# Line-length tidying of a hybrid attention and PEER kernel: semaphore declarations, the gelu multiply helper, and host-side weight packing and argument tables

A Trainium2 kernel in raw Bass, reviewed for correctness before it was run.

## The reference

~~~python
import math
import jax, jax.numpy as jnp
from jax import lax
import numpy as np
D_MODEL = 1024
BATCH = 1
SEQ = 256
DEPTH = 1
HEAD_DIM = 64
N_HEADS_DIL = 8
N_HEADS_SB = 8
D_DIL = N_HEADS_DIL * HEAD_DIM
D_SB = N_HEADS_SB * HEAD_DIM
D_MIX = D_DIL + D_SB
DIL_PATTERNS = ((128, 1), (512, 4), (2048, 16))
Q_BLOCK = 128
ROPE_THETA = 500000.0
ROPE_DIM = HEAD_DIM // 4
N_MEM = 256
MEM_HEADS = 4
MEM_HEAD_DIM = 128
D_MEM_ATTN = MEM_HEADS * MEM_HEAD_DIM
PEER_HEADS = 8
PEER_NKEYS = 128
PEER_N_EXPERTS = PEER_NKEYS * PEER_NKEYS
PEER_DKEY = 256
PEER_TOPK = 16
PEER_TOKEN_BLOCK = 128
EPS = 1e-6
POS_OFFSET_MAX = 1024
kernel_name = "hybrid_dilated_stickbreaking_peer_block"
def rmsnorm(x, g):
    xf = x.astype(jnp.float32)
    y = xf * lax.rsqrt(jnp.mean(xf * xf, axis=-1, keepdims=True) + EPS)
    return (y * g.astype(jnp.float32)).astype(x.dtype)
def partial_rope(x, positions):
    inv_freq = ROPE_THETA ** (-jnp.arange(0, ROPE_DIM, 2, dtype=jnp.float32) / ROPE_DIM)
    ang = positions.astype(jnp.float32)[:, None, :, None] * inv_freq
    cos, sin = jnp.cos(ang), jnp.sin(ang)
    xf = x.astype(jnp.float32)
    x1 = xf[..., :ROPE_DIM // 2]
    x2 = xf[..., ROPE_DIM // 2:ROPE_DIM]
    out = jnp.concatenate([x1 * cos - x2 * sin, x2 * cos + x1 * sin, xf[..., ROPE_DIM:]], axis=-1)
    return out.astype(x.dtype)
def split_heads(t, n_heads, head_dim):
    b, s, _ = t.shape
    return t.reshape(b, s, n_heads, head_dim).transpose(0, 2, 1, 3)
def merge_heads(t):
    b, h, s, d = t.shape
    return t.transpose(0, 2, 1, 3).reshape(b, s, h * d)
def dilated_window_attention(q, k, v):
    b, h, s, dh = q.shape
    scale = dh ** -0.5
    n_blocks = s // Q_BLOCK
    def block(i):
        start = i * Q_BLOCK
        qb = lax.dynamic_slice_in_dim(q, start, Q_BLOCK, axis=2)
        t = start + jnp.arange(Q_BLOCK)
        outs, lses = [], []
        for window, dilation in DIL_PATTERNS:
            n_k = window // dilation + 1
            idx = t[:, None] - dilation * jnp.arange(n_k)[None, :]
            valid = idx >= 0
            idx = jnp.maximum(idx, 0)
            kg = jnp.take(k, idx, axis=2)
            vg = jnp.take(v, idx, axis=2)
            sc = jnp.einsum('bhqd,bhqjd->bhqj', qb, kg).astype(jnp.float32) * scale
            sc = jnp.where(valid, sc, -jnp.inf)
            m = jnp.max(sc, axis=-1, keepdims=True)
            p = jnp.exp(sc - m)
            den = jnp.sum(p, axis=-1, keepdims=True)
            o = jnp.einsum('bhqj,bhqjd->bhqd', p, vg.astype(jnp.float32)) / den
            outs.append(o)
            lses.append(m + jnp.log(den))
        lse = jnp.concatenate(lses, axis=-1)
        w = jax.nn.softmax(lse, axis=-1)
        o = jnp.einsum('bhqp,bhqpd->bhqd', w, jnp.stack(outs, axis=-2))
        return o.astype(q.dtype)
    out = lax.map(block, jnp.arange(n_blocks))
    return jnp.moveaxis(out, 0, 2).reshape(b, h, s, dh)
def stick_breaking_attention(q, k, v):
    b, h, s, dh = q.shape
    scale = dh ** -0.5
    n_blocks = s // Q_BLOCK
    key_pos = jnp.arange(s)
    vf = v.astype(jnp.float32)
    def block(i):
        start = i * Q_BLOCK
        qb = lax.dynamic_slice_in_dim(q, start, Q_BLOCK, axis=2)
        t = start + jnp.arange(Q_BLOCK)
        z = jnp.einsum('bhqd,bhkd->bhqk', qb, k).astype(jnp.float32) * scale
        causal = key_pos[None, :] < t[:, None]
        log_1m = jnp.where(causal, jax.nn.log_sigmoid(-z), 0.0)
        after = lax.cumsum(log_1m, axis=3, reverse=True) - log_1m
        a = jnp.where(causal, jnp.exp(jax.nn.log_sigmoid(z) + after), 0.0)
        o = jnp.einsum('bhqk,bhkd->bhqd', a, vf)
        return o.astype(q.dtype)
    out = lax.map(block, jnp.arange(n_blocks))
    return jnp.moveaxis(out, 0, 2).reshape(b, h, s, dh)
def memory_cross_attention(h_n, mem_n, w_q, w_kv, g_q, g_k, w_o):
    q = split_heads(h_n @ w_q, MEM_HEADS, MEM_HEAD_DIM)
    kv = mem_n @ w_kv
    k = split_heads(kv[..., :D_MEM_ATTN], MEM_HEADS, MEM_HEAD_DIM)
    v = split_heads(kv[..., D_MEM_ATTN:], MEM_HEADS, MEM_HEAD_DIM)
    q = rmsnorm(q, g_q)
    k = rmsnorm(k, g_k)
    sc = jnp.einsum('bhsd,bhmd->bhsm', q, k).astype(jnp.float32) * (MEM_HEAD_DIM ** -0.5)
    p = jax.nn.softmax(sc, axis=-1)
    o = jnp.einsum('bhsm,bhmd->bhsd', p, v.astype(jnp.float32)).astype(h_n.dtype)
    return merge_heads(o) @ w_o
def peer_ffn(x_n, w_q, sub_keys, u, v):
    b, s, d = x_n.shape
    n_blocks = (b * s) // PEER_TOKEN_BLOCK
    xb = x_n.reshape(n_blocks, PEER_TOKEN_BLOCK, d)
    def block(xc):
        q = (xc @ w_q).reshape(PEER_TOKEN_BLOCK, PEER_HEADS, 2, PEER_DKEY // 2)
        sc = jnp.einsum('thpc,hpnc->thpn', q, sub_keys).astype(jnp.float32)
        top_s, top_i = lax.top_k(sc, PEER_TOPK)
        cand_s = top_s[:, :, 0, :, None] + top_s[:, :, 1, None, :]
        cand_i = top_i[:, :, 0, :, None] * PEER_NKEYS + top_i[:, :, 1, None, :]
        cand_s = cand_s.reshape(PEER_TOKEN_BLOCK, PEER_HEADS, PEER_TOPK * PEER_TOPK)
        cand_i = cand_i.reshape(PEER_TOKEN_BLOCK, PEER_HEADS, PEER_TOPK * PEER_TOPK)
        best_s, best_pos = lax.top_k(cand_s, PEER_TOPK)
        experts = jnp.take_along_axis(cand_i, best_pos, axis=-1)
        g = jax.nn.softmax(best_s, axis=-1)
        ue = jnp.take(u, experts, axis=0)
        ve = jnp.take(v, experts, axis=0)
        act = jax.nn.gelu(jnp.einsum('td,thkd->thk', xc, ue).astype(jnp.float32), approximate=False)
        y = jnp.einsum('thk,thkd->td', (g * act).astype(ve.dtype), ve)
        return y
    y = lax.map(block, xb)
    return y.reshape(b, s, d)
def setup_inputs(seed: int = 0) -> dict:
    key = jax.random.key(seed)
    ks = jax.random.split(key, 24)
    f32 = jnp.float32
    def nrm(k, shape, scale):
        return jax.random.normal(k, shape, f32) * scale
    def gain(k, shape):
        return 1.0 + 0.02 * jax.random.normal(k, shape, f32)
    x = jax.random.normal(ks[0], (BATCH, SEQ, D_MODEL), f32)
    mem = jax.random.normal(ks[1], (BATCH, N_MEM, D_MODEL), f32)
    offset = jax.random.randint(ks[2], (BATCH, 1), 0, POS_OFFSET_MAX, dtype=jnp.int32)
    positions = (offset + jnp.arange(SEQ, dtype=jnp.int32)[None, :]).astype(jnp.int32)
    return {
        "x": x,
        "mem": mem,
        "positions": positions,
        "norm_mix_g": gain(ks[3], (DEPTH, D_MODEL)),
        "w_in": nrm(ks[4], (DEPTH, D_MODEL, 3 * D_MIX), D_MODEL ** -0.5),
        "qnorm_g_dil": gain(ks[5], (DEPTH, HEAD_DIM)),
        "knorm_g_dil": gain(ks[6], (DEPTH, HEAD_DIM)),
        "out_norm_g_dil": gain(ks[7], (DEPTH, D_DIL)),
        "out_norm_g_sb": gain(ks[8], (DEPTH, D_SB)),
        "w_out": nrm(ks[9], (DEPTH, D_MIX, D_MODEL), D_MIX ** -0.5),
        "norm_mem_g": gain(ks[10], (DEPTH, D_MODEL)),
        "norm_memtok_g": gain(ks[11], (DEPTH, D_MODEL)),
        "w_q_mem": nrm(ks[12], (DEPTH, D_MODEL, D_MEM_ATTN), D_MODEL ** -0.5),
        "w_kv_mem": nrm(ks[13], (DEPTH, D_MODEL, 2 * D_MEM_ATTN), D_MODEL ** -0.5),
        "qnorm_g_mem": gain(ks[14], (DEPTH, MEM_HEAD_DIM)),
        "knorm_g_mem": gain(ks[15], (DEPTH, MEM_HEAD_DIM)),
        "w_o_mem": nrm(ks[16], (DEPTH, D_MEM_ATTN, D_MODEL), D_MEM_ATTN ** -0.5),
        "norm_ffn_g": gain(ks[17], (DEPTH, D_MODEL)),
        "w_q_peer": nrm(ks[18], (DEPTH, D_MODEL, PEER_HEADS * PEER_DKEY), D_MODEL ** -0.5),
        "peer_sub_keys": nrm(ks[19], (DEPTH, PEER_HEADS, 2, PEER_NKEYS, PEER_DKEY // 2), (PEER_DKEY // 2) ** -0.5),
        "peer_u": nrm(ks[20], (DEPTH, PEER_N_EXPERTS, D_MODEL), D_MODEL ** -0.5),
        "peer_v": nrm(ks[21], (DEPTH, PEER_N_EXPERTS, D_MODEL), 0.25),
    }
def reference(x, mem, positions, norm_mix_g, w_in, qnorm_g_dil, knorm_g_dil, out_norm_g_dil,
              out_norm_g_sb, w_out, norm_mem_g, norm_memtok_g, w_q_mem, w_kv_mem, qnorm_g_mem,
              knorm_g_mem, w_o_mem, norm_ffn_g, w_q_peer, peer_sub_keys, peer_u, peer_v):
    h = x
    for l in range(DEPTH):
        h_n = rmsnorm(h, norm_mix_g[l])
        proj = h_n @ w_in[l]
        q_a = proj[..., 0 * D_DIL:1 * D_DIL]
        k_a = proj[..., 1 * D_DIL:2 * D_DIL]
        v_a = proj[..., 2 * D_DIL:3 * D_DIL]
        off = 3 * D_DIL
        q_b = proj[..., off + 0 * D_SB:off + 1 * D_SB]
        k_b = proj[..., off + 1 * D_SB:off + 2 * D_SB]
        v_b = proj[..., off + 2 * D_SB:off + 3 * D_SB]
        qa = partial_rope(rmsnorm(split_heads(q_a, N_HEADS_DIL, HEAD_DIM), qnorm_g_dil[l]), positions)
        ka = partial_rope(rmsnorm(split_heads(k_a, N_HEADS_DIL, HEAD_DIM), knorm_g_dil[l]), positions)
        va = split_heads(v_a, N_HEADS_DIL, HEAD_DIM)
        o_a = merge_heads(dilated_window_attention(qa, ka, va))
        qb = split_heads(q_b, N_HEADS_SB, HEAD_DIM)
        kb = split_heads(k_b, N_HEADS_SB, HEAD_DIM)
        vb = split_heads(v_b, N_HEADS_SB, HEAD_DIM)
        o_b = merge_heads(stick_breaking_attention(qb, kb, vb))
        mixed = jnp.concatenate([rmsnorm(o_a, out_norm_g_dil[l]), rmsnorm(o_b, out_norm_g_sb[l])], axis=-1)
        h = h + mixed @ w_out[l]
        h_n = rmsnorm(h, norm_mem_g[l])
        mem_n = rmsnorm(mem, norm_memtok_g[l])
        h = h + memory_cross_attention(h_n, mem_n, w_q_mem[l], w_kv_mem[l], qnorm_g_mem[l],
                                       knorm_g_mem[l], w_o_mem[l])
        h_n = rmsnorm(h, norm_ffn_g[l])
        h = h + peer_ffn(h_n, w_q_peer[l], peer_sub_keys[l], peer_u[l], peer_v[l])
    return h
_drawn_inputs = setup_inputs
def setup_inputs(seed=0):
    import zlib
    import numpy as np
    out = dict(_drawn_inputs(seed))
    spreads = {}
    factors = {'qnorm_g_dil': 4.009,
     'knorm_g_dil': 4.029,
     'out_norm_g_dil': 4.088,
     'out_norm_g_sb': 4.352,
     'norm_mem_g': 8.0,
     'norm_memtok_g': 8.0,
     'qnorm_g_mem': 8.0,
     'knorm_g_mem': 8.0,
     'norm_ffn_g': 30.22}
    for name, (base, spread) in spreads.items():
        noise = np.random.default_rng([zlib.crc32(name.encode()), seed]).standard_normal(out[name].shape)
        drawn = base * np.exp(spread * noise) if base else spread * noise
        out[name] = __import__('jax').numpy.asarray(drawn.astype(out[name].dtype))
    for name, factor in factors.items():
        out[name] = (out[name] * factor).astype(out[name].dtype)
    return out
~~~

## The kernel before

This version passed the check below.

Parts that the change does not touch are left out, as marked.

~~~python
from contextlib import ExitStack
import numpy as np
import concourse.bass as bass
import concourse.mybir as mybir
F32 = mybir.dt.float32
F32R = mybir.dt.float32r
I32 = mybir.dt.int32
U32 = mybir.dt.uint32
ALU = mybir.AluOpType
ACT = mybir.ActivationFunctionType
AX = mybir.AxisListType.X
P = 128
D = 1024
SEQ = 256
NT = SEQ // P
KD = D // P
HD = 64
NH = 8
ROPE = HD // 4
HALF = ROPE // 2
MH, MHD = 4, 128
PH, TOPK = 8, 16
NKEY = 128
NBLK = 2 * PH
EPS = 1e-6
CAND = [TOPK // (a + 1) for a in range(TOPK)]
NCAND = sum(CAND)
TAPS = (128, 512, 2048), (1, 4, 16)
WSLOTS = 5
WHALF = 2048
HI_SLOTS = 4
(Q_B, K_B, Q_A, K_A, V_B, V_A, K_MEM, OUT0, OUT1, Q_MEM, V_MEM, O_MEM, PEER0) = range(13)
PEER_UNITS = 4
KEYS_HALF = 2 * (PEER0 + PEER_UNITS)
(X_ROWS, MEM_ROWS, MIXED_ROWS, QUERY_ROWS, FFN_ROWS) = range(5)
GROUPS = NKEY // 4
TOP_PAIRS = (4, 3, 3, 3, 3)
BEST_PAIRS = (2, 3, 3)
MATCH_ROUNDS = 4
G_CAND = len(TOP_PAIRS)
G_MATCH = G_CAND + len(BEST_PAIRS)
G_GATES = G_MATCH + 3 * MATCH_ROUNDS
G_BUILD = G_GATES + 1
QUADS = SEQ // 4
PAIRS = (GROUPS - 1 - G_BUILD) // 2
PLACES = [p for p in range(16) if p % 4 != 3]
assert 2 * sum(TOP_PAIRS) == NT * NBLK and 2 * sum(BEST_PAIRS) == NT * PH == 4 * MATCH_ROUNDS
assert G_BUILD + 2 * PAIRS + 1 == GROUPS and PAIRS * len(PLACES) + 4 == QUADS
LOWEST = -3.0e38
MASKED = -1.0e30
TWO_PI_PARTS = (6.28125, 0.0019340515136718750, float(2 * np.pi - 6.28125 - 0.0019340515136718750))
MAGIC = 1.5 * 2.0 ** 23
PI_SAFE = 3.1415925
# ... lines 54 to 60 left out
def hybrid_layer(nc, x, mem, pos, weights, row_gains, cols, head_gains, u_t, v_t, out, h_kept, gelu_kept):
    inv_freq = np.float32(500000.0) ** (-np.arange(0, ROPE, 2, dtype=np.float32) / np.float32(ROPE))
    with ExitStack() as ctx:
        def sb(name, shape, dt=F32):
            return ctx.enter_context(nc.sbuf_tensor(name, shape, dt))
        def sem(name):
            return ctx.enter_context(nc.semaphore(name))
        def room_twice(name, shape, parts):
            typed, end = [], 0
            with ExitStack() as room:
                for part, first, n in parts:
                    if first > end:
                        room.enter_context(nc.sbuf_tensor(f"before_{part}", [P, first - end], F32))
                    typed.append(room.enter_context(nc.sbuf_tensor(part, [P, n], F32R)))
# ... lines 75 to 129 left out
        h_room = h[:].rearrange("p t n -> p (t n)")
        gelus = h_room[:, 0:1024].rearrange("p (s t) -> p s t", s=4)
        hot_i = [part[:, n * 512:(n + 1) * 512].rearrange("p (q n) -> p q n", q=4)
                 for part in (h_room[:, 1024:2048], tmp[:, 4096:5120]) for n in range(2)]
        hot_j, (hot_j_parts,) = room_twice("hot_j", [P, 4, 4, P], [("hot_j_parts", 0, WHALF)])
        h_back = hot_j[:].rearrange("p b q n -> p (b q n)")
        first_gelus = h_back.rearrange("p (g s t) -> p g s t", g=2, s=4)
        route_t = tmp[:, 5376:6144].rearrange("p (n t) -> p n t", n=3)
        part_hi = sb("part_hi", [P, 4, 512], F32R)
        part_lo = sb("part_lo", [P, 4, 512], F32R)
        x_hi = sb("x_hi", [P, KD, SEQ], F32R)
        x_lo = sb("x_lo", [P, KD, SEQ], F32R)
        v_hi = [part_hi, x_hi[:].rearrange("p (m k) t -> p m (k t)", m=4)]
        v_lo = [part_lo, x_lo[:].rearrange("p (m k) t -> p m (k t)", m=4)]
        acts_room, (acts_split,) = room_twice("acts_room", [P, 4, SEQ], [("acts_split", 0, 4 * SEQ)])
        a_hi, a_lo = (acts_split[:, w * 2 * SEQ:(w + 1) * 2 * SEQ].rearrange("p (b t) -> p b t", b=2) for w in range(2))
        gain_row = [gain_row0, acts_room[:].rearrange("p b t -> p (b t)")]
        hi_slots = [part_hi[:], part_lo[:], hot_j_parts[:].rearrange("p (k n) -> p k n", k=4),
                    hi_slot[:].rearrange("p (k n) -> p k n", k=4)]
        ident = sb("ident", [P, P])
        iota_key = sb("iota_key", [P, P])
        iota_cand = sb("iota_cand", [P, NCAND])
        gain = sb("gain", [P, 2])
        posi = sb("posi", [P, NT], I32)
        posf = sb("posf", [P, NT])
        freq = sb("freq", [P, HALF])
        cossin = sb("cossin", [P, 2, NT, HALF])
        one = sb("one", [P, 1])
        stat = sb("stat", [P, 5, 32])
        ps = ctx.enter_context(nc.psum_tensor("ps", [P, 8, 512], F32))
        def bank(b, n=1):
            return ps[:, b:b + n, :].rearrange("p b n -> p (b n)")
        loaded_x = [sem(f"loaded_x{t}") for t in range(NT)]
        loaded_mem, loaded_c = sem("loaded_mem"), sem("loaded_c")
        gain_loaded = [sem("gain_loaded0"), sem("gain_loaded1")]
        w_loaded = [sem(f"w_loaded{s}") for s in range(WSLOTS)]
        w_hi_ready, w_lo_ready = sem("w_hi_ready"), sem("w_lo_ready")
        w_used = sem("w_used")
        ident_ready, masks_ready = sem("ident_ready"), sem("masks_ready")
        pool_step, one_ready = sem("pool_step"), sem("one_ready")
        sumsq, mean_ready, root_ready = sem("sumsq"), sem("mean_ready"), sem("root_ready")
        rows_normed, x_psum = sem("rows_normed"), sem("x_psum")
        x_hi_ready, x_lo_ready = sem("x_hi_ready"), sem("x_lo_ready")
        b_taken = [sem(f"b_taken{t}") for t in range(NT)]
        a_mixed, out_projected, h_ready = sem("a_mixed"), sem("out_projected"), sem("h_ready")
        taken = [sem(f"taken{u}") for u in range(PEER0 + PEER_UNITS)]
        qk_normed, at_psum, q_at_ready, k_at_ready = sem("qk_normed"), sem("at_psum"), sem("q_at_ready"), sem("k_at_ready")
        a_scores, a_max, a_exp, a_weighted, a_turned, a_out = (
            sem("a_scores"), sem("a_max"), sem("a_exp"), sem("a_weighted"), sem("a_turned"), sem("a_out"))
        a_prob_t = sem("a_prob_t")
        b_scores, b_log, b_soft, b_soft_masked, b_summed, b_stick, b_stick_masked, b_out = (
            sem("b_scores"), sem("b_log"), sem("b_soft"), sem("b_soft_masked"), sem("b_summed"),
            sem("b_stick"), sem("b_stick_masked"), sem("b_out"))
        b_evens = sem("b_evens")
        mk_normed, mk_psum, mk_ready = sem("mk_normed"), sem("mk_psum"), sem("mk_ready")
        mq_projected, mq_taken = sem("mq_projected"), sem("mq_taken")
        mq_psum, mq_ready = sem("mq_psum"), sem("mq_ready")
        m_scores, m_max, m_exp, m_weighted, m_turned, m_out, m_out_hi, m_out_lo, o_projected = (
            sem("m_scores"), sem("m_max"), sem("m_exp"), sem("m_weighted"), sem("m_turned"),
            sem("m_out"), sem("m_out_hi"), sem("m_out_lo"), sem("o_projected"))
        m_prob_t = [sem(f"m_prob_t{t}") for t in range(NT)]
        angles, sines = sem("angles"), sem("sines")
        key_scores, key_scores_taken = sem("key_scores"), sem("key_scores_taken")
        best_centred, gates_exp = sem("best_centred"), sem("gates_exp")
        routed, route_psum, route_ready = sem("routed"), sem("route_psum"), sem("route_ready")
        raw_loaded = [sem(f"raw_loaded{s}") for s in range(4)]
        part_hi_ready, part_lo_ready, part_used = sem("part_hi_ready"), sem("part_lo_ready"), sem("part_used")
        gelu_done = sem("gelu_done")
        hots_ready, gated = sem("hots_ready"), sem("gated")
        g_done, g_taken, acts_ready = sem("g_done"), sem("g_taken"), sem("acts_ready")
        h_stored, h_back_loaded = sem("h_stored"), sem("h_back_loaded")
        gelu_stored = [sem(f"gelu_stored{s}") for s in range(4)]
        first_gelus_loaded = [sem("first_gelus_loaded0"), sem("first_gelus_loaded1")]
        gelu_loaded = [sem(f"gelu_loaded{s}") for s in range(4)]
        a_hi_ready, a_lo_ready = sem("a_hi_ready"), sem("a_lo_ready")
        top_step, best_step, match_step = sem("top_step"), sem("best_step"), sem("match_step")
        out_ready, stored = sem("out_ready"), sem("stored")
        dve_step, act_step = sem("dve_step"), sem("act_step")
        block = ctx.enter_context(nc.Block())
        G_QM, G_KM = 0, 1
        rows1, rows2 = (part[:, 0:2048].rearrange("p (t n) -> p t n", t=NT) for part in (t1, t2))
        ROWS = rows1, rows2, mixed, rows1, rows1
        o_hi, o_lo = mem_hi, mem_lo
        X_PARTS = (x_hi, x_lo), (mem_hi, mem_lo), (x_hi, x_lo), (x_hi, x_lo), (x_hi, x_lo)
        def hi_of(n):
            return hi_slots[n % HI_SLOTS]
        def lo_of(n):
            return ring_lo[n % WSLOTS][:].rearrange("p (k n) -> p k n", k=4)
        def hi_free(n):
            return max(n - HI_SLOTS + 1, 0)
        @block.sync
        def _(sp):
            def load_weights(first, last):
                for n in range(first, last + 1):
                    if n >= WSLOTS:
                        sp.wait_ge(w_used, n - WSLOTS + 1)
                    sp.dma_start(ring[n % WSLOTS], weights[n]).then_inc(w_loaded[n % WSLOTS], 16)
            def load_gain(i):
                if i >= 2:
                    sp.wait_ge(rows_normed, 2 * (i - 1))
                sp.dma_start(gain_row[i % 2], row_gains[i:i + 1].partition_broadcast(P)).then_inc(gain_loaded[i % 2], 16)
            sp.dma_start(h[:, 0, :], x[0:P]).then_inc(loaded_x[0], 16)
            load_gain(X_ROWS)
            sp.dma_start(h[:, 1, :], x[P:SEQ]).then_inc(loaded_x[1], 16)
            load_weights(0, 1)
            sp.dma_start(rows2, mem.rearrange("(t p) n -> p t n", p=P)).then_inc(loaded_mem, 16)
            load_gain(MEM_ROWS)
            load_weights(2, 3)
            sp.dma_start(gain[:], cols).then_inc(loaded_c, 16)
            sp.dma_start(hgain, head_gains.partition_broadcast(P)).then_inc(loaded_c, 16)
            sp.dma_start(posi[:], pos).then_inc(loaded_c, 16)
            load_weights(4, 9)
            load_gain(MIXED_ROWS)
# ... lines 243 to 256 left out
            def store_gelu(i, s):
                sp.wait_ge(gelu_done, i + 1)
                sp.dma_start(gelu_kept[i], gelus[:, s, :]).then_inc(gelu_stored[s], 16)
            def load_first_gelus(g):
                for s in range(4):
                    sp.wait_ge(gelu_stored[s], 16 * (g + 1))
                sp.dma_start(first_gelus[:, g], gelu_kept[4 * g:4 * g + 4].rearrange(
                    "s p t -> p s t")).then_inc(first_gelus_loaded[g], 16)
            for g in (1, 2):
                for s in range(4):
                    load(u_t, g, s, g * 4 + s)
                    if g * 4 + s >= 6:
                        store_gelu(g * 4 + s - 6, (s + 2) % 4)
            with sp.Fori(3, GROUPS) as g:
                for s in range(4):
                    load(u_t, g, s, g * 4 + s)
                    store_gelu(g * 4 + (s - 6), (s + 2) % 4)
            for s in range(4):
                load(v_t, GROUPS, s, s)
                store_gelu(NKEY + s - 6, (s + 2) % 4)
                if s == 1:
                    sp.wait_ge(g_done, QUADS)
                    load_first_gelus(0)
            for s in range(4):
                if s >= 2:
                    store_gelu(NKEY - 4 + s, s)
                load(v_t, GROUPS + 1, s, s + 4)
                if s == 1:
                    load_first_gelus(1)
            for s in range(4):
                sp.wait_ge(gelu_stored[s], 16 * GROUPS)
            with sp.Fori(GROUPS + 2, 2 * GROUPS) as g:
                for s in range(4):
                    load(v_t, g, s, g * 4 + (s - NKEY))
                    sp.wait_ge(acts_ready, g * 4 + (s - NKEY - 3))
                    sp.dma_start(gelus[:, s, :], gelu_kept[g * 4 + (s - NKEY)]).then_inc(gelu_loaded[s], 16)
            sp.wait_ge(h_stored, 16)
            sp.dma_start(h_back, h_kept).then_inc(h_back_loaded, 16)
# ... lines 295 to 332 left out
        def _(pe):
# ... lines 334 to 425 left out
            def turn_qk(w):
                for c in range(4):
                    for t in range(NT):
                        ins = pe.transpose(ps[:, 4 + 2 * w + c // 2, (c % 2) * SEQ + t * P:][:, 0:P],
                                           qk_a[:, t, w, c * P:(c + 1) * P], ident[:])
                ins.then_inc(at_psum, 1)
            pe.wait_ge(taken[V_B], 1)
            pe.wait_ge(qk_normed, 1)
            turn_qk(0)
            stick_sums(1)
# ... lines 436 to 438 left out
            pe.wait_ge(b_stick, 4)
            pe.wait_ge(q_at_ready, 1)
            pe.wait_ge(k_at_ready, 1)
            for par in range(2):
                rows = slice(HD * par, HD * par + HD)
# ... lines 444 to 454 left out
            for t in range(NT):
                for hh in range(NH):
                    for sblk in range(t + 1):
                        g, j = hh // 4, (0, 2, 1, 3)[hh % 4]
                        st = sticks[:, 4 * g + j, :]
                        at = t * P if sblk == 0 else SEQ
                        ins = pe.matmul(ps[:, 6 + t, hh * HD:(hh + 1) * HD], st[:, at:at + P],
                                        v_b[:, sblk, hh * HD:(hh + 1) * HD], start=(sblk == 0), stop=(sblk == t))
# ... lines 463 to 471 left out
            for t in range(NT):
                pe.wait_ge(a_prob_t, (1, 3)[t])
                for hh in range(NH):
                    slot = (hh % 2) * 4 + hh // 2
                    for sblk in range(t + 1):
                        at = slot * P if t == 0 else 1024 + slot * SEQ + sblk * P
                        ins = pe.matmul(ps[:, 6 + t, hh * HD:(hh + 1) * HD], t1[:, at:at + P],
                                        v_a[:, sblk, hh * HD:(hh + 1) * HD], start=(sblk == 0), stop=(sblk == t))
# ... lines 480 to 656 left out
        def _(act):
# ... lines 658 to 660 left out
            roots = [0]
            def root(cols):
                roots[0] += 1
                act.wait_ge(mean_ready, roots[0])
                act.activation(stat[:, 2, cols], stat[:, 1, cols], ACT.Sqrt).then_inc(root_ready, 1)
            def squares(junk, src, col):
                act.activation(junk, src, ACT.Square, accum_out=stat[:, 0, col:col + 1]).then_inc(sumsq, 1)
# ... lines 668 to 739 left out
            sticks_exp(1)
            act.wait_ge(at_psum, 2)
            act.activation(k_at.rearrange("p b t -> p (b t)"), bank(6, 2), ACT.Copy).then_inc(k_at_ready, 1)
            weights_hi(15)
            for n in range(16):
# ... lines 745 to 829 left out
            def gelu(group, s, first=False):
                c = group * 4 + s
                act.wait_ge(part_used, 2 * c + 2)
                if not first:
                    act.wait_ge(gelu_stored[s], 16 * group)
                act.activation(gelus[:, s, :], ps[:, s, 0:SEQ], ACT.Gelu).then_inc(gelu_done, 1)
            def gate_rows(n, b):
                act.wait_ge(hots_ready, n + 1)
# ... lines 838 to 898 left out
            def high_v(g, s, a, first=False):
                c = g * 4 + s
                if a == 0:
                    act.wait_ge(raw_loaded[s], 16 * (g + 1))
                act.wait_ge(part_used, (2 * c - 3 + a if s < 2 else 2 * NKEY) if first else 2 * c + (a - 7))
                act.activation(v_hi[s // 2][:, 2 * (s % 2) + a, :], raw[:, s, a * 512:(a + 1) * 512],
                               ACT.Copy).then_inc(part_hi_ready, 1)
            def high_act(c, b, first=False):
                if not first:
                    act.wait_ge(part_used, 2 * c - 2)
                act.wait_ge(acts_ready, c - (NKEY - 1))
                act.activation(a_hi[:, b, :], big[:, bass.ds((c - NKEY) * SEQ, SEQ)],
                               ACT.Copy).then_inc(a_hi_ready, 1)
# ... lines 912 to 927 left out
        def _(dve):
# ... lines 929 to 932 left out
            means = [0]
            def mean(cols, width, sums=0):
                if sums:
                    dve.wait_ge(sumsq, sums)
                means[0] += 1
                dve.tensor_scalar(stat[:, 1, cols], stat[:, 0, cols], 1.0 / width, EPS, ALU.mult,
                                  ALU.add).then_inc(mean_ready, 1)
            def inverse(cols):
                dve.wait_ge(root_ready, means[0])
                chain(dve.reciprocal(stat[:, 2, cols], stat[:, 2, cols]))
            def norm_rows(i, src, t, col):
                if t == 0:
                    dve.wait_ge(gain_loaded[i % 2], 16 * (i // 2 + 1))
                dve.scalar_tensor_tensor(ROWS[i][:, t, :], src[:, t, :], stat[:, 2, col:col + 1], gain_row[i % 2],
                                         ALU.mult, ALU.mult).then_inc(rows_normed, 1)
            def weights_lo(n):
                dve.wait_ge(w_hi_ready, n + 1)
# ... lines 950 to 988 left out
            for c in range(2):
# ... lines 990 to 997 left out
                if c:
                    ins.then_inc(angles, 1)
                else:
                    chain(ins)
            weights_lo(4)
# ... lines 1003 to 1013 left out
            for window, dilation in zip(TAPS[0][1:], TAPS[1][1:]):
# ... lines 1015 to 1017 left out
                chain(dve.scalar_tensor_tensor(taps, w[2], 0.0, taps, ALU.is_equal, ALU.add))
            chain(dve.scalar_tensor_tensor(taps, w[0], 0.0, taps, ALU.is_ge, ALU.mult))
            chain(dve.tensor_scalar(untapped, taps, 0.0, MASKED, ALU.is_equal, ALU.mult))
            weights_lo(8)
            weights_lo(9)
# ... lines 1023 to 1028 left out
            sq = t1[:, 0:2048]
            chain(dve.tensor_tensor(sq, flat, flat, ALU.mult))
            weights_lo(11)
            chain(dve.tensor_reduce(stat[:, 0, :], sq.rearrange("p (g d) -> p g d", d=HD), AX, ALU.add))
            mean(slice(0, 32), HD)
            inverse(slice(0, 32))
            chain(dve.tensor_tensor(by_head, by_head, stat[:, 2, :].unsqueeze(2).broadcast_to([P, 32, HD]), ALU.mult))
            weights_lo(12)
            for t in range(NT):
                for w_ in range(2):
                    part = qk_a[:, t, w_, :].rearrange("p (h d) -> p h d", d=HD)
                    ins = dve.tensor_tensor(part, part, hgain[:, w_, :].unsqueeze(1).broadcast_to([P, NH, HD]),
                                            ALU.mult)
                    step.on(ins)
            dve.wait_ge(dve_step, step.n)
            dve.wait_ge(sines, 1)
            for t in range(NT):
# ... lines 1046 to 1050 left out
                for o, a, b in ((r[0], x1, cos), (r[1], x2, sin), (r[2], x2, cos), (r[3], x1, sin)):
                    step.on(dve.tensor_tensor(o, a, b, ALU.mult))
                dve.wait_ge(dve_step, step.n)
                step.on(dve.tensor_tensor(x1, r[0], r[1], ALU.subtract))
                ins = dve.tensor_tensor(x2, r[2], r[3], ALU.add)
            ins.then_inc(qk_normed, 1)
            weights_lo(13)
            sticks_soft(1)
            weights_lo(14)
            dve.wait_ge(w_used, 2 * (V_A + 1))
            dve.tensor_copy(v_a.rearrange("p t n -> p (t n)"), bank(6, 2)).then_inc(taken[V_A], 1)
            dve.wait_ge(at_psum, 1)
            dve.tensor_copy(q_at.rearrange("p b t -> p (b t)"), bank(4, 2)).then_inc(q_at_ready, 1)
            parts = [(t2[:, n * 1024:(n + 1) * 1024].rearrange("p (h s) -> p h s", h=(NH, 4, 4)[n]),
                      bank(2 * n, 2).rearrange("p (h s) -> p h s", h=(NH, 4, 4)[n]),
                      (P, 0, 0)[n], ((0, 8), (8, 12), (12, 16))[n]) for n in range(3)]
            for n, (p_, z, s0, (lo_, hi_)) in enumerate(parts):
# ... lines 1068 to 1071 left out
                dve.tensor_scalar(stat[:, 3, lo_:hi_], stat[:, 3, lo_:hi_], -HD ** -0.5, None,
                                  ALU.mult).then_inc(a_max, 1)
            dve.wait_ge(b_out, 1)
            dve.tensor_copy(mixed[:, 0, 512:1024], bank(6)).then_inc(b_taken[0], 1)
            weights_lo(15)
            for n, (p_, z, s0, (lo_, hi_)) in enumerate(parts):
                dve.wait_ge(a_exp, hi_)
                dve.tensor_tensor(p_, p_, taps[:, s0:SEQ].unsqueeze(1).broadcast_to([P, hi_ - lo_, SEQ - s0]),
                                  ALU.mult).then_inc(a_weighted, 1)
            mean(slice(0, 2), 512, 6)
            inverse(slice(0, 2))
            dve.wait_ge(gain_loaded[MIXED_ROWS % 2], 16 * (MIXED_ROWS // 2 + 1))
            for t in range(NT):
                part = mixed[:, t, 512:1024]
                step.on(dve.scalar_tensor_tensor(part, part, stat[:, 2, t:t + 1], gain_row[MIXED_ROWS % 2][:, 512:1024],
                                                 ALU.mult, ALU.mult))
            for n, (p_, z, s0, (lo_, hi_)) in enumerate(parts):
                dve.wait_ge(a_weighted, n + 1)
# ... lines 1090 to 1092 left out
            for t in range(NT):
                dve.wait_ge(a_out, t + 1)
                for par in range(2):
                    ins = dve.tensor_tensor(
                        mixed[:, t, 0:512].rearrange("p (a r d) -> p a r d", r=2, d=HD)[:, :, par, :],
                        bank(6 + t).rearrange("p (a r d) -> p a r d", r=2, d=HD)[:, :, par, :],
                        stat[:, 4, 8 * t + 4 * par:8 * t + 4 * par + 4].unsqueeze(2).broadcast_to([P, 4, HD]),
                        ALU.mult)
                    if par == 0:
                        step.on(ins)
# ... lines 1103 to 1109 left out
                dve.scalar_tensor_tensor(part, part, stat[:, 2, 2 + t:3 + t], gain_row[MIXED_ROWS % 2][:, 0:512],
                                         ALU.mult, ALU.mult).then_inc(rows_normed, 1)
                weights_lo(16 + t)
            dve.wait_ge(taken[K_MEM], 1)
            by_head = k_mem.rearrange("p t (h d) -> p (t h) d", d=MHD)
            chain(dve.tensor_tensor(sq_mem, k_mem, k_mem, ALU.mult))
            chain(dve.tensor_reduce(stat[:, 0, 8:16], sq_mem.rearrange("p t (h d) -> p (t h) d", d=MHD), AX, ALU.add))
            mean(slice(8, 16), MHD)
            inverse(slice(8, 16))
            dve.tensor_tensor(by_head, by_head, stat[:, 2, 8:16].unsqueeze(2).broadcast_to([P, 8, MHD]),
                              ALU.mult).then_inc(mk_normed, 1)
            turned_lo(MIXED_ROWS, 1, 2)
            def add_to_h(t, b):
# ... lines 1123 to 1129 left out
            dve.tensor_scalar(k_memt.rearrange("p b t -> p (b t)"), bank(0, 2), gain[:, G_KM:G_KM + 1], None,
                              ALU.mult).then_inc(mk_ready, 1)
            weights_lo(18)
            dve.wait_ge(w_used, 2 * (OUT1 + 1))
# ... lines 1134 to 1141 left out
            def query_scale(t):
                cols4 = slice(16 + 4 * t, 20 + 4 * t)
                dve.wait_ge(mq_taken, t + 1)
                chain(dve.tensor_tensor(sq_mem[:, t, :], q_mem[:, t, :], q_mem[:, t, :], ALU.mult))
                chain(dve.tensor_reduce(stat[:, 0, cols4], sq_mem[:, t, :].rearrange("p (h d) -> p h d", d=MHD), AX,
                                        ALU.add))
                mean(cols4, MHD)
                inverse(cols4)
                chain(dve.tensor_scalar(stat[:, 2, cols4], stat[:, 2, cols4], MHD ** -0.5, None, ALU.mult))
            def take_queries(t):
                dve.wait_ge(mq_psum, t + 1)
                dve.tensor_scalar(q_at[:, :, t * P:(t + 1) * P], bank(7 - 2 * t).rearrange("p (b t) -> p b t", b=MH),
                                  gain[:, G_QM:G_QM + 1], None, ALU.mult).then_inc(mq_ready, 1)
            def greatest(t):
                four = slice(4 * t, 4 * t + 4)
                dve.wait_ge(m_scores, t + 1)
                chain(dve.tensor_reduce(stat[:, 3, four], bank(2 * t, 2).rearrange("p (g m) -> p g m", g=4), AX, ALU.max))
                dve.scalar_tensor_tensor(stat[:, 3, four], stat[:, 3, four], -1.0, stat[:, 2, 16 + 4 * t:20 + 4 * t],
                                         ALU.mult, ALU.mult).then_inc(m_max, 1)
            query_scale(0)
            take_queries(0)
# ... lines 1163 to 1168 left out
            for t in range(NT):
# ... lines 1170 to 1173 left out
                dve.tensor_tensor(part, part, stat[:, 4, four].unsqueeze(2).broadcast_to([P, 4, SEQ]),
                                  ALU.mult).then_inc(m_weighted, 1)
            weights_lo(23)
            dve.wait_ge(m_turned, 2)
# ... lines 1178 to 1201 left out
            def low_part(c, s, a):
                part = 2 * (s % 2) + a
                dve.wait_ge(part_hi_ready, 2 * c + (a + 1))
                dve.tensor_tensor(part_lo[:, part, :], raw[:, s, a * 512:(a + 1) * 512],
                                  part_hi[:, part, :].bitcast(F32), ALU.subtract).then_inc(part_lo_ready, 1)
            def beside(c, steps, halves=8):
                done = 0
                for n in range(halves):
                    low_part(c + n // 2, n // 2 % 4, n % 2)
                    upto = len(steps) * (n + 1) // halves
                    for emit in steps[done:upto]:
                        emit()
# ... lines 1214 to 1230 left out
            for g, pairs in enumerate(TOP_PAIRS):
                beside(4 * g, [f for n in range(pair, pair + pairs)
                               for f in largest(n, (top_val, top_pos, scores), top_step,
                                                (key_scores_taken, 2 * n // NBLK + 1) if 2 * n % NBLK == 0 else None)])
                pair += pairs
            dve.wait_ge(top_step, 5 * NT * NBLK)
# ... lines 1237 to 1251 left out
            numbers = [lambda: chain(dve.tensor_copy(top_id, top_pos)),
                       lambda: chain(dve.tensor_scalar(highs, highs, float(NKEY), None, ALU.mult))]
            pair = 0
            for g, pairs in enumerate(BEST_PAIRS):
# ... lines 1256 to 1268 left out
            def match_list(m, first=False):
# ... lines 1270 to 1274 left out
                return [lambda: after(0, lambda: dve.tensor_tensor(
                            match, iota_cand[:].unsqueeze(1).broadcast_to([P, TOPK, NCAND]),
                            at_.unsqueeze(2).broadcast_to([P, TOPK, NCAND]), ALU.is_equal)),
                        lambda: after(1, lambda: dve.tensor_tensor(
                            match, match, ids.unsqueeze(1).broadcast_to([P, TOPK, NCAND]), ALU.mult)),
                        lambda: after(2, lambda: dve.tensor_reduce(got, match, AX, ALU.add))]
            def match_round(r, first=False):
# ... lines 1282 to 1293 left out
                chain(dve.tensor_reduce(total, gate, AX, ALU.add))
                chain(dve.reciprocal(total, total))
            def take_route():
                dve.wait_ge(route_psum, 1)
                dve.tensor_copy(route_t.rearrange("p n t -> p (n t)"), bank(6, 2)[:, 0:3 * SEQ]).then_inc(route_ready, 1)
            beside(4 * G_GATES, [
                sum_gates,
                take_digits,
                lambda: chain(dve.tensor_copy(chosen[:, 0:2 * NT, :].rearrange("p n k -> p (n k)"), digit)),
                lambda: dve.tensor_tensor(gate, gate, total.unsqueeze(2).broadcast_to([P, NT * PH, TOPK]),
                                          ALU.mult).then_inc(routed, 1),
                lambda: None,
                lambda: None,
                lambda: None,
                take_route])
            dve.wait_ge(route_ready, 1)
            def hot_rows(n, b, first=False):
                if not first:
                    dve.wait_ge(g_done, n - 3)
                for w, rows in ((1, hot_j[:, b]), (0, hot_i[b])):
                    ins = dve.tensor_tensor(rows, iota_key[:].unsqueeze(1).broadcast_to([P, 4, P]),
                                            route_t[:, w, bass.ds(n * 4, 4)].unsqueeze(2).broadcast_to([P, 4, P]),
                                            ALU.is_equal)
                ins.then_inc(hots_ready, 1)
            def build_pair(g, n, first=False):
                for p in range(16):
                    low_part((g + p // 8) * 4 + p // 2 % 4, p // 2 % 4, p % 2)
                    if p in PLACES:
                        m = PLACES.index(p)
                        hot_rows(n + m, m % 4, first and m < 4)
            dve.wait_ge(h_stored, 16)
            build_pair(G_BUILD, 0, True)
            with dve.Fori(1, PAIRS) as r:
                build_pair(r * 2 + G_BUILD, r * len(PLACES))
            for p in range(8):
                low_part(NKEY - 4 + p // 2, p // 2, p % 2)
                if p < 4:
                    hot_rows(QUADS - 4 + p, p)
            def multiply(g, s, first=False):
                c = g * 4 + s
                if first:
                    dve.wait_ge(first_gelus_loaded[g - GROUPS], 16)
                else:
                    dve.wait_ge(gelu_loaded[s], 16 * (g - (GROUPS + 1)))
                part = big[:, bass.ds((c - NKEY) * SEQ, SEQ)]
                dve.tensor_tensor(part, part, first_gelus[:, g - GROUPS, s, :] if first else gelus[:, s, :], ALU.mult).then_inc(acts_ready, 1)
            def low_v(g, s):
                for a in range(2):
                    part = 2 * (s % 2) + a
                    dve.wait_ge(part_hi_ready, 2 * (g * 4 + s) + (a + 1))
                    dve.tensor_tensor(v_lo[s // 2][:, part, :], raw[:, s, a * 512:(a + 1) * 512],
                                      v_hi[s // 2][:, part, :].bitcast(F32), ALU.subtract).then_inc(part_lo_ready, 1)
            def low_act(c, b):
                dve.wait_ge(a_hi_ready, c - (NKEY - 1))
                dve.tensor_tensor(a_lo[:, b, :], big[:, bass.ds((c - NKEY) * SEQ, SEQ)],
                                  a_hi[:, b, :].bitcast(F32), ALU.subtract).then_inc(a_lo_ready, 1)
            dve.wait_ge(g_taken, QUADS)
            for s in range(4):
                multiply(GROUPS, s, True)
                low_v(GROUPS, s)
                if s < 2:
                    low_act(NKEY + s, s)
            for s in range(4):
                low_v(GROUPS + 1, s)
                low_act((GROUPS + 1) * 4 + s - 2, s % 2)
                multiply(GROUPS + 1, s, True)
            with dve.Fori(GROUPS + 2, 2 * GROUPS) as g:
                for s in range(4):
                    low_v(g, s)
                    low_act(g * 4 + (s - 2), s % 2)
                    multiply(g, s)
            low_act(2 * NKEY - 2, 0)
            low_act(2 * NKEY - 1, 1)
            dve.wait_ge(h_back_loaded, 16)
            for a in range(2):
                dve.wait_ge(part_used, 4 * NKEY - 1 + a)
                for t in range(NT):
                    part = h_back[:, (2 * t + a) * 512:(2 * t + a + 1) * 512]
                    dve.tensor_tensor(part, part, bank(2 * t + a), ALU.add).then_inc(out_ready, 1)
def kernel(x, mem, positions, norm_mix_g, w_in, qnorm_g_dil, knorm_g_dil, out_norm_g_dil, out_norm_g_sb, w_out,
           norm_mem_g, norm_memtok_g, w_q_mem, w_kv_mem, qnorm_g_mem, knorm_g_mem, w_o_mem, norm_ffn_g, w_q_peer,
           peer_sub_keys, peer_u, peer_v):
    import concourse.bacc as bacc
    from concourse.bass_utils import run_bass_kernel_spmd
    def blocks(w, n):
        k, c = w.shape[0] // P, w.shape[1] // n
        return np.ascontiguousarray(w.reshape(k, P, n, c).transpose(2, 1, 0, 3))
    def halves(units):
        n, p, k, c = units.shape
        return units.reshape(n, p, 2, k // 2, c).transpose(0, 2, 1, 3, 4).reshape(2 * n, p, k * c // 2)
    w_in, w_out, w_q_peer = np.asarray(w_in)[0], np.asarray(w_out)[0], np.asarray(w_q_peer)[0]
    w_kv = np.asarray(w_kv_mem)[0]
    mix = blocks(w_in, 6)
    keys = np.asarray(peer_sub_keys)[0].reshape(NBLK, NKEY, P).transpose(2, 0, 1).reshape(1, P, WHALF)
    weights = np.concatenate(
        [halves(mix[[3, 4, 0, 1, 5, 2]]), halves(blocks(w_kv, 2)[:1]), halves(blocks(w_out, 2)),
         halves(blocks(np.asarray(w_q_mem)[0], 1)), halves(blocks(w_kv, 2)[1:]), halves(blocks(np.asarray(w_o_mem)[0], 1)),
         halves(blocks(w_q_peer, PEER_UNITS)), keys], axis=0)
    row_gains = np.stack([np.asarray(norm_mix_g)[0], np.asarray(norm_memtok_g)[0],
                          np.concatenate([np.asarray(out_norm_g_dil)[0], np.asarray(out_norm_g_sb)[0]]),
                          np.asarray(norm_mem_g)[0], np.asarray(norm_ffn_g)[0]])
    cols = np.ascontiguousarray(np.stack([np.asarray(qnorm_g_mem)[0], np.asarray(knorm_g_mem)[0]], axis=1))
    head_gains = np.concatenate([np.asarray(qnorm_g_dil), np.asarray(knorm_g_dil)], axis=0)
    u_t = np.ascontiguousarray(np.asarray(peer_u)[0].reshape(NKEY, NKEY, KD, P).transpose(0, 3, 2, 1)).reshape(NKEY, P, D)
    v_t = np.asarray(peer_v)[0].reshape(NKEY, P, D)
    pos = np.ascontiguousarray(np.asarray(positions).reshape(NT, P).T)
    arrays = {"x": np.asarray(x)[0], "mem": np.asarray(mem)[0], "pos": pos, "weights": weights, "row_gains": row_gains, "cols": cols,
              "head_gains": head_gains, "u_t": u_t, "v_t": v_t}
    nc = bacc.Bacc("TRN2", target_bir_lowering=False, num_devices=1)
    args = [nc.dram_tensor(n, a.shape, mybir.dt.from_np(a.dtype), kind="ExternalInput").ap() for n, a in arrays.items()]
    out = nc.dram_tensor("out", (SEQ, D), F32, kind="ExternalOutput").ap()
    h_kept = nc.dram_tensor("h_kept", (P, NT * D), F32).ap()
    gelu_kept = nc.dram_tensor("gelu_kept", (NKEY, P, SEQ), F32).ap()
    hybrid_layer(nc, *args, out, h_kept, gelu_kept)
    r = run_bass_kernel_spmd(nc, [arrays], core_ids=[0])
    return r.results[0]["out"].reshape(1, SEQ, D)
~~~

## The change

The edit shortens over-long source lines in the kernel and its host wrapper. It wraps a tuple of semaphore declarations, names the gelu operand of the expert multiply before using it, and splits the weight concatenation and the input dictionary over more lines. The emitted instructions, the order of semaphores and the layout of the inputs are meant to stay as they were.

~~~diff
--- before.py
+++ after.py
@@ -172,9 +172,10 @@
         x_hi_ready, x_lo_ready = sem("x_hi_ready"), sem("x_lo_ready")
         b_taken = [sem(f"b_taken{t}") for t in range(NT)]
         a_mixed, out_projected, h_ready = sem("a_mixed"), sem("out_projected"), sem("h_ready")
         taken = [sem(f"taken{u}") for u in range(PEER0 + PEER_UNITS)]
-        qk_normed, at_psum, q_at_ready, k_at_ready = sem("qk_normed"), sem("at_psum"), sem("q_at_ready"), sem("k_at_ready")
+        qk_normed, at_psum, q_at_ready, k_at_ready = (
+            sem("qk_normed"), sem("at_psum"), sem("q_at_ready"), sem("k_at_ready"))
         a_scores, a_max, a_exp, a_weighted, a_turned, a_out = (
             sem("a_scores"), sem("a_max"), sem("a_exp"), sem("a_weighted"), sem("a_turned"), sem("a_out"))
         a_prob_t = sem("a_prob_t")
         b_scores, b_log, b_soft, b_soft_masked, b_summed, b_stick, b_stick_masked, b_out = (
@@ -1335,9 +1336,10 @@
                     dve.wait_ge(first_gelus_loaded[g - GROUPS], 16)
                 else:
                     dve.wait_ge(gelu_loaded[s], 16 * (g - (GROUPS + 1)))
                 part = big[:, bass.ds((c - NKEY) * SEQ, SEQ)]
-                dve.tensor_tensor(part, part, first_gelus[:, g - GROUPS, s, :] if first else gelus[:, s, :], ALU.mult).then_inc(acts_ready, 1)
+                kept = first_gelus[:, g - GROUPS, s, :] if first else gelus[:, s, :]
+                dve.tensor_tensor(part, part, kept, ALU.mult).then_inc(acts_ready, 1)
             def low_v(g, s):
                 for a in range(2):
                     part = 2 * (s % 2) + a
                     dve.wait_ge(part_hi_ready, 2 * (g * 4 + s) + (a + 1))
@@ -1386,9 +1388,10 @@
     mix = blocks(w_in, 6)
     keys = np.asarray(peer_sub_keys)[0].reshape(NBLK, NKEY, P).transpose(2, 0, 1).reshape(1, P, WHALF)
     weights = np.concatenate(
         [halves(mix[[3, 4, 0, 1, 5, 2]]), halves(blocks(w_kv, 2)[:1]), halves(blocks(w_out, 2)),
-         halves(blocks(np.asarray(w_q_mem)[0], 1)), halves(blocks(w_kv, 2)[1:]), halves(blocks(np.asarray(w_o_mem)[0], 1)),
+         halves(blocks(np.asarray(w_q_mem)[0], 1)), halves(blocks(w_kv, 2)[1:]),
+         halves(blocks(np.asarray(w_o_mem)[0], 1)),
          halves(blocks(w_q_peer, PEER_UNITS)), keys], axis=0)
     row_gains = np.stack([np.asarray(norm_mix_g)[0], np.asarray(norm_memtok_g)[0],
                           np.concatenate([np.asarray(out_norm_g_dil)[0], np.asarray(out_norm_g_sb)[0]]),
                           np.asarray(norm_mem_g)[0], np.asarray(norm_ffn_g)[0]])
@@ -1396,9 +1399,10 @@
     head_gains = np.concatenate([np.asarray(qnorm_g_dil), np.asarray(knorm_g_dil)], axis=0)
     u_t = np.ascontiguousarray(np.asarray(peer_u)[0].reshape(NKEY, NKEY, KD, P).transpose(0, 3, 2, 1)).reshape(NKEY, P, D)
     v_t = np.asarray(peer_v)[0].reshape(NKEY, P, D)
     pos = np.ascontiguousarray(np.asarray(positions).reshape(NT, P).T)
-    arrays = {"x": np.asarray(x)[0], "mem": np.asarray(mem)[0], "pos": pos, "weights": weights, "row_gains": row_gains, "cols": cols,
+    arrays = {"x": np.asarray(x)[0], "mem": np.asarray(mem)[0], "pos": pos, "weights": weights,
+              "row_gains": row_gains, "cols": cols,
               "head_gains": head_gains, "u_t": u_t, "v_t": v_t}
     nc = bacc.Bacc("TRN2", target_bir_lowering=False, num_devices=1)
     args = [nc.dram_tensor(n, a.shape, mybir.dt.from_np(a.dtype), kind="ExternalInput").ap() for n, a in arrays.items()]
     out = nc.dram_tensor("out", (SEQ, D), F32, kind="ExternalOutput").ap()
~~~

## The check

The check is the build for the chip, then a run in the instruction-level simulator with its race detector on. The run must end, and the outputs must be finite and agree with the reference within bounds. The ways it can end:

A. it passes
B. a data race: two accesses to the same memory (SBUF, PSUM or DRAM) that nothing orders, a PSUM bank conflict among them
C. a semaphore race: a wait that different increments can meet, or an increment or clear that is not ordered with a wait and can change what the wait sees
D. deadlock or hang: instructions wait on each other for ever, whether the build finds the cycle, the simulator stops, or the run times out
E. NaN or inf turns up in an output or on the way
F. wrong values: finite, but they differ from the reference by more than the check allows
G. a read of memory that was never written or still holds another tile's data, or an access out of bounds
H. the build refuses the kernel: no space, an operand or instruction that the hardware rules do not allow, or a check of the builder such as low-precision accumulation
I. the chip stops the program with an error

## The review, before the run

The diff has four hunks. Their offsets shift by 1, 1, 2 and 1 lines, and each shift equals the lines that the hunk itself adds. Nothing else in the file moved. The question is whether any hunk alters the emitted program or the host arrays.

**`multiply` (highest risk, inside a hardware loop).** The old operand was the inline conditional `first_gelus[:, g - GROUPS, s, :] if first else gelus[:, s, :]`. The new code binds the same conditional to `kept`.
- The conditional is still lazy. In `dve.Fori(GROUPS + 2, 2 * GROUPS)`, where `g` is a loop value, `first` is False, so `first_gelus` is never indexed with it.
- For the unrolled groups 32 and 33, the index `g - GROUPS` is 0 or 1, inside the two groups of `first_gelus`.
- `kept` is local to `multiply`, so it shadows nothing that a closure reads. Building it emits no instruction.
- The destination, `in0`, `in1`, `ALU.mult` and `.then_inc(acts_ready, 1)` are unchanged.

**Semaphores and buffers around `multiply`.**
- `acts_ready` rises once per expert, 128 times in all. `high_act` waits for `c - (NKEY - 1)`, which is 1 at c = 128 and 128 at c = 255.
- SP waits for `g * 4 + (s - NKEY - 3)` before refilling `gelus[:, s, :]`. At g = 35, s = 0 that is 9, the increment of c = 136, the previous reader of slot 0.
- At g = 34 the slot's last use was a store, closed by the wait `gelu_stored[s] >= 16 * GROUPS`. Each slot is stored 32 times at 16, giving 512.
- DVE waits `gelu_loaded[s] >= 16 * (g - (GROUPS + 1))`, which is 16 at g = 34, the first load. The refill of a slot waits on its consumer, so two loads never share the semaphore in flight.
- `first_gelus` lies in the `hot_j` room. `multiply` is preceded by `dve.wait_ge(g_taken, QUADS)` and `first_gelus_loaded`, and the load by `sp.wait_ge(g_done, QUADS)`. The later `h_back` load follows SP's last `acts_ready` wait of 252 + 3 - 131 = 124, well past the eighth multiply that last reads `first_gelus`.
- `big` is indexed by `(c - NKEY) * SEQ`, from 0 to 127 * 256, as before.

**Semaphore declarations.** `qk_normed, at_psum, q_at_ready, k_at_ready` unpack from a parenthesised tuple of four `sem` calls, in the same order with the same names. The count matches, no trailing comma nests the tuple, and allocation order is unchanged.

**`weights` concatenation.** The list has the same eight elements in the same order. Half counts are 12 + 2 + 4 + 2 + 2 + 2 + 8 + 1 = 33. `blocks(w_o_mem, 1)` has k = 4 and c = 1024, so it is one unit of two halves. `w_kv` gives K and V units separately, and the twelve named units before `PEER0` include both OUT halves. The expression is textually the one that passed, so the indexing cannot have changed.

**`arrays` dictionary.** Keys still run x, mem, pos, weights, row_gains, cols, head_gains, u_t, v_t. `args` is built in that order and matches the signature of `hybrid_layer`, followed by `out, h_kept, gelu_kept`. No key is dropped or duplicated.

**Other classes of fault.** No PSUM bank, matmul flag, DMA shape, dtype or tile size is touched. Uninitialised reads, numerics and space are those of the version that passed. Python syntax holds: every wrapped line is inside brackets, and `kept` has the indentation of `part`.

The place that deserves the least trust is the `kept` line, as the only edit inside code that emits instructions. It is closed by the laziness of the conditional and by identical operands.

Chances: A 97%, B 0.5%, C 0.5%, D 0.4%, E 0.2%, F 0.6%, G 0.2%, H 0.5%, I 0.1%.

Forecast: A

## The result

The version passed the check.

## Which parts matter

Each of these was run through the same check:

- the change without its part at lines 176 to 176 (from `qk_normed, at_psum, q_at_ready, k_at_ready = sem("qk_normed"), sem("at`) of the kernel before: passed the check
- the change without its part at lines 1339 to 1339 (from `dve.tensor_tensor(part, part, first_gelus[:, g - GROUPS, s, :] if firs`) of the kernel before: passed the check
- the change without its part at lines 1390 to 1390 (from `halves(blocks(np.asarray(w_q_mem)[0], 1)), halves(blocks(w_kv, 2)[1:])`) of the kernel before: passed the check

## Why

The change only re-wraps source lines and gives one operand a name. No operand, semaphore, wait or host array differs. Both versions passed. So did three further runs, each keeping the rest of the change and undoing one part: the semaphore tuple, the `multiply` helper, or the weight list. None of those three decides the result.

**The multiply helper.** This is the only edit inside code that emits instructions for an engine.
- `kept = first_gelus[:, g - GROUPS, s, :] if first else gelus[:, s, :]` evaluates only the chosen branch.
- For the unrolled groups 32 and 33, `g - GROUPS` is 0 or 1, the two groups of `first_gelus`.
- In `dve.Fori(GROUPS + 2, 2 * GROUPS)` the helper runs with `first` False, so the loop value never indexes `first_gelus`. There `kept` depends only on the Python integer `s`.
- A version that first built both views and then chose would have indexed a two-group view with `g - GROUPS` from 2 to 31 (not run).

**The increment on that line.** `.then_inc(acts_ready, 1)` stays on the `tensor_tensor` itself, once per block of 128 experts, 128 times.
- `high_act` waits for `c - (NKEY - 1)`, from 1 at c = 128 to 128 at c = 255.
- SP waits for `g * 4 + (s - NKEY - 3)` before it refills a slot of `gelus`. At g = 35, s = 0 that is 9, the increment of c = 136, which last read slot 0.
- All 128 calls share this line, so dropping the increment in the rewrite would leave `high_act` short from its first wait, at c = 128 (not run).
- The refill waits for the multiply, and that multiply waited for `gelu_loaded[s]`. So one load per semaphore is in flight at a time.

**Reuse of the `hot_j` room.** `first_gelus` and `h_back` are views of it. The load back of h follows SP's last `acts_ready` wait, 252 + 3 - 131 = 124, and the last read of `first_gelus` is the eighth multiply.

**Semaphore tuple.** Four names unpack from four `sem` calls in the same order. Swapping two calls would only exchange the semaphores' labels, but a missing call would stop the unpacking when the Python runs (not run).

**Weight list.** The eight entries keep their order and give 12 + 2 + 4 + 2 + 2 + 2 + 8 + 1 = 33 halves. The keys land at index 32, which equals `KEYS_HALF = 2 * (PEER0 + PEER_UNITS)`. Had the V_MEM and O_MEM entries changed places while wrapping, every half would still have the same shape, so the build would accept it and the numbers would be wrong (not run).

**Argument dictionary.** `args` is built in dictionary order and passed positionally to `hybrid_layer`. The keys keep the order of the signature. A key moved to another place would bind the wrong tensor to a parameter (not run).

**Not settled.** No run leaves out the dictionary part alone; the passing whole covers it only together with the rest. No listing of the built program is shown, so identity of the two instruction streams follows from reading the source.

## On a chip

Since the source emits the same instructions as before, the edit itself adds no question for a chip; this rests on the code. The Trainium skill's page "ScalarE: Activation LUTs" says activations are evaluated from piecewise cubic tables to a per-function error budget, and nothing shown tells whether the simulator reproduces those tables for `ACT.Gelu` in this kernel.

## The review in hindsight

The forecast was right. The step that decided it was the reading of `kept`: "The conditional is still lazy", followed by the two calling contexts, the groups 32 and 33 and the loop where `first` is False. The counts for `acts_ready`, `gelu_loaded` and the `hot_j` room check out against the code.

Two statements are wrong, though neither affected the result. The first is: "Their offsets shift by 1, 1, 2 and 1 lines, and each shift equals the lines that the hunk itself adds." Every hunk replaces one line by two, so each adds exactly 1. The headers start at 172/172, 1335/1336, 1386/1388 and 1396/1399, shifts of 0, 1, 2 and 3. The conclusion drawn from it, that nothing else in the file moved, does follow from the correct numbers. The second is "`acts_ready` rises once per expert": the count of 128 is right, but each increment covers one block of 128 of the 16384 experts.

## What to carry to other kernels

In a formatting change, compare the operands, the attached increment and the evaluation order of each rewritten line, and give most care to lines inside helpers that a hardware loop calls. When an inline conditional gets a name, check that only the chosen branch is still evaluated, because the other may index a small view with the loop value. For host-side lists and dictionaries that are packed or passed by position, check the order of the entries, since equal shapes would hide an exchange from the build.
